# A change to a kernel

A Trainium2 kernel in raw Bass. Each change is traced through the code before it is run; then its result is given, and at the end why.

## The inputs

From the reference program:

~~~python
D_MODEL = 1024
BATCH = 1
SEQ = 256
DEPTH = 2
D_MIX = D_MODEL
HG_HEADS = 4
HG_DK = 64
HG_DV = 64
HG_QK = HG_HEADS * HG_DK
HG_W = HG_HEADS * HG_DV
GD_HEADS = 4
GD_DK = 128
GD_DV = 128
GD_QK = GD_HEADS * GD_DK
GD_W = GD_HEADS * GD_DV
RG_W = D_MIX - HG_W - GD_W
RG_BLOCKS = 4
RG_BD = RG_W // RG_BLOCKS
RG_C = 8.0
CONV_W = 4
D_FF = 2816
CHUNK = 64
EPS = 1e-6
SPLIT_SIZES = (HG_QK, HG_QK, HG_W, HG_W, GD_QK, GD_QK, GD_W, GD_W, GD_HEADS, GD_HEADS, RG_W, RG_W)
SPLIT_POINTS = tuple(int(p) for p in np.cumsum(SPLIT_SIZES)[:-1])
N_IN = int(sum(SPLIT_SIZES))
DEPTH_2 = 1
PLE_DIM = 256
RET_HEADS = 4
RET_QK_DIM = 256
RET_V_DIM = 512
RET_CHUNK = 128
RET_ROPE_BASE = 10000.0
DIL_GROUPS = ((128, 1), (512, 4), (2048, 16))
DIL_SLOTS = 8
DIL_HEAD_DIM = 64
DIL_BLOCK = 128
ROPE_THETA = 500000.0
ROPE_DIM = DIL_HEAD_DIM // 4
D_FF_2 = 4 * D_MODEL
RET_QK_W = RET_HEADS * RET_QK_DIM
RET_V_W = RET_HEADS * RET_V_DIM
DIL_HEADS = len(DIL_GROUPS) * DIL_SLOTS
def setup_inputs(seed=0):
    out = dict(first_inputs(seed))
    for name, value in second_inputs(seed + 1).items():
        if name != "x":
            out[name + "_2"] = value
    return out
def setup_inputs(seed=0):
    import zlib
    import numpy as np
    out = dict(_drawn_inputs(seed))
    spreads = {}
    factors = {'hg_norm_w': 4.696,
     'gd_norm_w': 3.373,
     'rg_br': 6.645,
     'rg_bi': 4.56,
     'norm_ffn2': 3.65,
     'b_gate_2': 8.0,
     'g_post_mix_2': 4.082,
     'g_pre_mlp_2': 12.963,
     'g_post_mlp_2': 19.656,
     'g_pre_ple_2': 33.549,
     'b_ple_gate_2': 64.0,
     'g_post_ple_2': 25.806}
    for name, (base, spread) in spreads.items():
        noise = np.random.default_rng([zlib.crc32(name.encode()), seed]).standard_normal(out[name].shape)
        drawn = base * np.exp(spread * noise) if base else spread * noise
        out[name] = jnp.asarray(drawn.astype(out[name].dtype))
    for name, factor in factors.items():
        out[name] = (out[name] * factor).astype(out[name].dtype)
    return out
~~~

## The kernel

This version passes the check below. Parts that the changes do not touch are left out, as marked.

~~~python
from contextlib import ExitStack
import numpy as np
import concourse.bass as bass
from concourse import mybir
ALU = mybir.AluOpType
ACT = mybir.ActivationFunctionType
AX = mybir.AxisListType
F32 = mybir.dt.float32
F32R = mybir.dt.float32r
I32 = mybir.dt.int32
P = 128
T = 256
NT = T // P
# ... lines 14 to 17 left out
PC = 256
PANEL = KD * PC
# ... lines 20 to 26 left out
RET_H, RET_QK, RET_V = 4, 256, 512
# ... lines 28 to 92 left out
def build(nc, ap, out, stop_at=None):
    ctx = ExitStack()
    with ctx:
# ... lines 96 to 98 left out
        def sem(name):
            if name not in sems:
                sems[name] = ctx.enter_context(nc.semaphore(name))
            return sems[name]
# ... lines 103 to 125 left out
        acc = ctx.enter_context(nc.psum_tensor("acc", [P, KD * T], F32))
        colb4 = ctx.enter_context(nc.psum_tensor("colb", [P, 4, 2 * T], F32))
        colb, aux = colb4[:, 0:3, :], colb4[:, 3, :]
        bank = [acc[:, 512 * i:512 * i + 512] for i in range(4)]
# ... lines 130 to 197 left out
        rv = view(4096, NT, RET_H * RET_V)
# ... lines 199 to 210 left out
        dtok = arena[:, 9216:9216 + 8 * PC].rearrange("p (s j n) -> p s j n", s=2, j=NT)
# ... lines 212 to 241 left out
        acc_reader = [None]
        def panel(src, kt, ncols, kind, xop, ready, **more):
            nonlocal n_col, n_act, n_dve, n_row
            r = dict(p=len(panels), src=src, kt=kt, nc=ncols, kind=kind, xop=xop, ready=ready, **more)
            if kind != "row" and early[0]:
                n_scaled[0] += 1
                r.update(xop=g_op(early[1]["ops"]), ready=[], gained=count["fill"] if early[0] == EARLY else None, scaled=n_scaled[0],
# ... lines 249 to 268 left out
        def wide(w, c0, ready, dst, between=None, fn=ACT.Copy):
            nonlocal n_col, n_act
            for half in range(2):
                if half and between:
                    between()
                get = (lambda kk, half=half: u_op(4 * half + kk))
                r = dict(p=len(panels), src=w[:, 4 * half:4 * half + 4, c0:c0 + 2 * PC], kt=KD // 2, nc=2 * PC, kind="W",
                         xop=get, ready=ready, half=half, c=n_col, by="act", dst=dst, fn=fn)
                panels.append(r)
                schedule.append(("panel", r))
            for m in range(NT):
                n_act += 1
                bank_users.append(("act", n_act))
                n_col += 1
            r["n"] = n_act
            return r
        def resident(w, xop, ready, dst):
            nonlocal n_col, n_act
            r = dict(p=len(panels), src=kpn(w), kt=2, nc=D, kind="P", xop=xop, ready=ready, c=n_col, by="act", dst=dst,
# ... lines 288 to 296 left out
        def step(name, **more):
            schedule.append((name, dict(panel=len(panels), nx=count["x"], op=len(ops), **more)))
# ... lines 299 to 318 left out
        def x_update(kind, **more):
            count["x"] += 1
            step("x_update", kind=kind, group=count["group"], first=0, **more)
            if kind in ("half", "whole"):
                acc_reader[0] = ("x_updated", 4 * count["x"])
            if kind == "post":
                count["normed"] += 1
                acc_reader[0] = ("acc_normed", 4 * count["normed"])
        def operand(src, ready):
            r = dict(r=len(ops), src=src, ready=ready)
# ... lines 329 to 337 left out
        def row_gemm_panel(w, i, r, first, last, base=None, woven=False, by_token=False):
            if r is not None:
                ready = [("op_ready", r["r"] + 1)]
                r["panel"] = len(panels)
                get = op_tiles(r)
            else:
                ready = base[0]
                get = (lambda kk, i=i: base[1](2 * i + kk))
            if first and acc_reader[0]:
                ready = ready + [acc_reader[0]]
            p = panel(kpn(w)[:, 2 * i:2 * i + 2, :], 2, D, "row", get, ready, first=first, last=last, woven=woven, by_token=by_token)
# ... lines 349 to 355 left out
        def two_banks(r, c0, pair):
            a = 0 if (c0 % 3 == 0) == (pair == 0) else 2
            r.update(both=n_both[0], banks=slice(a, a + 2),
                     free=[n for n in range(c0 - 3, c0) if n % 3 in (a, a + 1)] if r["c"] - c0 < 2 else None)
            n_both[0] += 1
            last_both[r["c"]] = n_both[0]
        def ffn(layer, gain, gate, up, down):
            f = pre_norm(gain, KD * layer)
            n = D_FF // PC
            todo = None
            first_both = None
            for i in range(n):
                g = panel(kpn(gate)[:, :, i * PC:(i + 1) * PC], KD, PC, "A", u_op, [("u_ready", 4 * f)],
# ... lines 369 to 379 left out
                u = panel(kpn(up)[:, :, i * PC:(i + 1) * PC], KD, PC, "A", u_op, [], by="dve",
# ... lines 381 to 395 left out
        def mixer(l):
            f = pre_norm("norm_mix", KD * l)
            w = kpn(ap["w_in"][l])
            ready = [("u_ready", 4 * f)]
            def cp(c0, n, kind, evac, by="act", **more):
                return panel(w[:, :, c0:c0 + n], KD, n, kind, u_op, ready, by=by, evac=evac, **more)["n"]
            def y_operand(i, ready):
                r = operand(u32[:, 2 * i:2 * i + 2, :].rearrange("p a b -> p (a b)"), [ready])
# ... lines 404 to 406 left out
            def gd_panel(i, **more):
                return cp(1024 + i * PC, PC, "A",
                          ("tap", gd_in[:, 2 * i:2 * i + 2, 3:], qkv[:, 2 * i:2 * i + 2, :], 48 * l + 36 + 2 * i), **more)
            b = cp(RGX0, PC, "A", ("copy", rg_in[:, :, 3:], 0))
            e = gd_panel(0)
            step("rg_conv", l=l, evac=b)
            def held(c0, dst):
                return panel(w[:, :, c0:c0 + PC], KD, PC, "A", u_op, ready, by="act", evac=("silu", dst), evac_later=True)
            f = cp(256, PC, "A", ("sigmoid", hf), split_first=True)
# ... lines 416 to 447 left out
            for n in range(4):
                step("hg_exponents", l=l, n=n)
            step("hg_q", l=l, evac=q["n"])
            d = cp(RGX0 + PC, PC, "A", ("gelu", rgate))
            step("rg_sweep", l=l)
            step("hg_powers", l=l, n=0)
            step("gd_x0", l=l)
            e = cp(512, PC, "B", ("copy", hv, 0), next_later=True)
            for n in (1, 2, 3):
                step("hg_powers", l=l, n=n)
            step("hg_first", l=l)
            step("rg_end", l=l, evac=d)
            n = 0
            for i in range(1, 7):
                step("gd_y", l=l, i=i)
                for half in range(2):
                    if n < 9 and (half == 0 or i <= 3):
                        step("hg_level", l=l, n=n, evac=e)
                        n += 1
                    if half == 0:
                        step("gd_z", l=l, i=i)
                    if n <= 9 and (half == 0 or i <= 3) and n + 3 < 8:
                        step("hg_exponents", l=l, n=n + 3)
                if i == 1:
                    y_rg = operand(u32[:, 6:8, :].rearrange("p a b -> p (a b)"), [("rg_y", l + 1)])
                    step("op_hi", r=y_rg)
                if i == 4:
                    step("op_lo", r=y_rg)
            acc_reader[0] = ("gd_solved", 2 * l + 2)
            woven = row_gemm_panel(ap["w_out"][l], 3, y_rg, True, False, woven=True)
            step("hg_out", l=l, woven=woven)
            step("gd_chunks", l=l)
            y_hg = y_operand(0, ("hg_y", l + 1))
            step("gd_norm", l=l)
            row_gemm_panel(ap["w_out"][l], 0, y_hg, False, False)
            tail_c[l] = n_col
            ready = [("gd_orstd", 2 * l + 1)]
            step("gd_out", l=l, i=0)
            y_gd = y_operand(1, ("gd_out", 2 * l + 1))
            e = cp(2560 + PC, PC, "A", ("silu", z[:, 2:4, :]))
            step("gd_out", l=l, i=1, evac=e)
            row_gemm_panel(ap["w_out"][l], 1, y_gd, False, False)
            y_gd = y_operand(2, ("gd_out", 2 * l + 2))
            row_gemm_panel(ap["w_out"][l], 2, y_gd, False, True)
            x_update("whole")
        for l in range(DEPTH):
            ffn(l, "norm_ffn1", ap["ffn1_gate"][l], ap["ffn1_up"][l], ap["ffn1_down"][l])
            if stop_at == "ffn1":
                break
            mixer(l)
            if stop_at == "mix":
                break
            ffn(l, "norm_ffn2", ap["ffn2_gate"][l], ap["ffn2_up"][l], ap["ffn2_down"][l])
            if stop_at == "layer":
                break
        def second_block():
            f = pre_norm("final_mix_2", 0, root="final_root")
            count["x"] += 1
            w = kpn(ap["w_in_2"][0])
            ready = [("u_ready", 4 * f)]
            def cp(c0, kind, evac):
                return panel(w[:, :, c0:c0 + PC], KD, PC, kind, u_op, ready, by="act", evac=evac)["n"]
            step("ret_tables", f=f)
            step("load_p")
            for i in range(8):
                e = cp(i * PC, "A", ("copy", rqk[:, 2 * i:2 * i + 2, :], 0))
                if i == 1:
                    step("final_squares")
                if i == 3:
                    step("final_strips")
                if i == 4:
                    step("final_total")
                if i == 5:
                    step("final_x")
                if i == 6:
                    step("ret_sines")
            step("rope", evac=e)
            step("dil_tables")
            for i in range(4):
                g = wide(w, 4096 + 2 * i * PC, ready, rg[:, :, 2 * i * PC:2 * (i + 1) * PC], fn=ACT.Silu)["n"]
# ... lines 528 to 535 stand in the diff
                for i in range(2):
                    r = operand(rt_banks[h][i], [("ret_turned", 2 * h + i + 1)])
# ... lines 538 to 555 stand in the diff
            ret_rows(0, 1)
            ret_turn(2)
            step("ret_values", h=3, evac=e)
            ret_rows(1, 0)
            ret_rows(1, 1)
            ret_turn(3)
            step("dil_sines")
            for h in (2, 3):
                for i in range(2):
                    ret_rows(h, i)
            step("ya")
            acc_reader[0] = ("ya_ready", 1)
            base = 6144
            for i in range(6):
                r = wide(w, base + 2 * i * PC, ready, dtok[:, i % 2, :, :])
                r["tok"] = i
                step("dil_rope", i=i, evac=r["n"])
                if i:
                    step("dil_turn", i=2 * i - 2)
                    step("dil_turn", i=2 * i - 1)
            for i in range(3):
                if i == 2:
                    step("dil_first", units=(0, 1))
                e = wide(w, base + 3072 + 2 * i * PC, ready, av[:, :, 2 * i * PC:2 * (i + 1) * PC],
                         (lambda: step("dil_first", units=(2, 3))) if i == 2 else None)["n"]
                if i == 0:
                    step("dil_turn", i=10)
                    step("dil_turn", i=11)
            step("dil", evac=e)
            for i in range(4):
                r = panel(w[:, :, 10752 + i * PC:10752 + (i + 1) * PC], KD, PC, "A", u_op, [], by="act",
                          evac=("gate_bias", act_t[:, i % 2, :], "b_gate_2", 2 * i, i), in_dil=i == 0)
                step("gate_ya", i=i, evac=r["n"])
                if i == 1:
                    step("dil_end")
                if i == 2:
                    rs = [operand(u32[:, 2 * j:2 * j + 2, :].rearrange("p a b -> p (a b)"), [("dil_ot", j + 1)]) for j in range(2)]
                    for o in rs:
                        step("op_hi", r=o)
                        step("op_lo", r=o)
            for i in range(2):
                row_gemm_panel(ap["w_dil_out_2"][0], i, rs[i], i == 0, i == 1)
            step("yb")
            acc_reader[0] = ("yb_ready", 4)
            rs_dil = len(ops)
            rs = []
            for i in range(4):
                e = cp(11776 + i * PC, "A", ("gate_bias", sga[:, 2 * i:2 * i + 2, :], "b_gate_2", KD + 2 * i, None))
                step("mixed", i=i, evac=e, dil_op=rs_dil)
                r = operand(u32[:, 2 * i:2 * i + 2, :].rearrange("p a b -> p (a b)"), [("mixed_ready", i + 1)])
                step("op_hi", r=r)
                step("op_lo", r=r)
                rs.append(r)
            for i in range(4):
                if i == 3:
                    p_op = operand(p32[:, :, :].rearrange("p a b -> p (a b)"), [("p_loaded", 16)])
                    step("op_hi", r=p_op)
                    step("op_lo", r=p_op)
                row_gemm_panel(ap["w_o_2"][0], i, rs[i], i == 0, i == 3)
            n = norm_sum("acc")
            p_op["panel"] = len(panels)
            resident(ap["w_ple_in_2"][0], op_tiles(p_op), [("op_ready", p_op["r"] + 1)], ple_e)
            x_update("post", norm=n, gain="g_post_mix_2")
            if stop_at == "mix2":
                return
            f = pre_norm("g_pre_mlp_2", 0)
            todo = []
            for i in range(16):
                panel(kpn(ap["w_up_2"][0])[:, :, i * PC:(i + 1) * PC], KD, PC, "A", u_op,
                      [("u_ready", 4 * f)], by="act", evac=("relu", len(ops)))
                step("relu2", r=len(ops), evac=n_act)
                if i >= 3:
                    if i == 15:
                        step("acc_turn", n=count["turn"])
                    row_gemm_panel(ap["w_down_2"][0], i - 3, todo.pop(0), i == 3, False, by_token=i < 15)
                    if i == 14:
                        acc_out()
                r = operand(hid[:, len(ops) % 2, :], [("hid_ready", i + 1)] + [("panel_used", len(panels) + 1)] * (i == 0))
                todo.append(r)
                for o in todo if i == 1 else [r] if i else []:
                    step("op_hi", r=o)
# ... lines 637 to 644 left out
            for i in range(4):
                e = panel(kpn(ap["w_ple_gate_2"][0])[:, :, i * PC:(i + 1) * PC], KD, PC, "A", u_op,
# ... lines 647 to 682 left out
        def chunk_of(v, b):
            return v[:, 2 * PC * b:2 * PC * b + 2 * PC]
# ... lines 685 to 860 left out
        def _(pe):
            def mm(o, a, b, start=True, stop=True):
                return pe.matmul(o, a, b, start=start, stop=stop, skip_group_check=True)
            def row_part(r, part):
                wh = split_view(w_hi, r).rearrange("p (k n) -> p k n", k=r["kt"])
                wl = split_view(w_lo, r).rearrange("p (k n) -> p k n", k=r["kt"])
                op_ready = dict(r["ready"]).get("op_ready")
                if part == 1:
                    pe.wait_ge(sem("w_lo_ready"), r["p"] + 1)
                if part == 2 and op_ready:
                    pe.wait_ge(sem("op_ready"), op_ready)
                for kk in range(r["kt"]):
                    xh, xl = r["xop"](kk)
                    for i in range(4 if r["by_token"] else 0):
                        last = mm(bank[i], (xh, xh, xl)[part][:, P * (i // 2):P * (i // 2) + P],
                                  (wh, wl, wh)[part][:, kk, 2 * T * (i % 2):2 * T * (i % 2) + 2 * T],
                                  r["first"] and part == 0 and kk == 0, False)
                    for m in range(0 if r["by_token"] else KD):
                        last = mm(acc[:, T * m:T * m + T], (wh, wl, wh)[part][:, kk, P * m:P * m + P], (xh, xh, xl)[part],
                                  r["first"] and part == 0 and kk == 0 and m % 2 == 0, False)
                return last
            def col_part(r, part, b, stop=False):
                w = split_view((w_hi, w_hi, w_lo)[part], r).rearrange("p (k n) -> p k n", k=r["kt"])
                u_ready = dict(r["ready"]).get("u_ready")
                if r["p"] < 2:
                    if part != 1:
                        first_ready(pe, ("hi", "", "lo")[part], r["p"], b)
                elif part == 2 and b == 0:
                    pe.wait_ge(sem("w_lo_ready"), r["p"] + 1)
                if part == 1 and b == 1 and r.get("half") == 1 and r["p"] > 1:
                    parts_sum(r)
                if r.get("gained") and part == 1:
                    pe.wait_ge(sem("gained"), 4 * (r["gained"] - 1) + b + 1)
                if u_ready and part < 2:
                    pe.wait_ge(sem(("u_hi_ready", "u_ready")[part]), u_ready - 3 + b)
                for kk in (2 * b, 2 * b + 1):
                    if r.get("gained") and part == 0:
                        if kk == 0 and r.get("first_half"):
                            pe.wait_ge(sem("g_first"), r["first_half"])
                        elif kk == 1 or kk % 2 == 0:
                            pe.wait_ge(sem("g_hi_ready"), 4 * (r["gained"] - 1) + b + 1)
                    xh, xl = r["xop"](kk)
                    xo = (xh, xl, xh)[part]
                    for m in range(max(r["nc"] // P, 1)):
                        o, m_ = col_bank(r)[:, T * m:T * m + T], slice(P * m, P * m + P)
                        pair = (w[:, kk, m_], xo) if r["kind"] == "A" else (xo[:, m_], w[:, kk, :])
                        last = mm(o, *pair, part == 0 and kk == 0 and m == 0, stop and kk == 2 * b + 1)
                return last
            def two_bank_panel(r):
                if r["free"]:
                    for n in r["free"]:
                        evacuated(pe, n)
                else:
                    pe.wait_ge(sem("both_added"), r["both"] - 1)
                for name, v in r["ready"]:
                    pe.wait_ge(sem(name), v)
                o = colb4[:, r["banks"], :]
                wh, wl = (split_view(w, r).rearrange("p (k n) -> p k n", k=KD) for w in (w_hi, w_lo))
                pe.wait_ge(sem("w_hi_ready"), r["p"] + 1)
                for kk in range(KD):
                    for m in range(2):
                        mm(o[:, m, :].rearrange("p (a t) -> p a t", t=T), wh[:, kk, P * m:P * m + P], u_both[:, :, kk, :], kk == 0, False)
                pe.wait_ge(sem("w_lo_ready"), r["p"] + 1)
                for kk in range(KD):
                    for m in range(2):
                        last = mm(o[:, m, 0:T], wl[:, kk, P * m:P * m + P], u_hi[:, kk, :], False, kk == KD - 1)
                last.then_inc(sem("panel_used"), 1)
            def strips(o, n, b):
                pe.wait_ge(sem("sq_ready"), 4 * (n - 1) + b + 1)
                for kk in (2 * b, 2 * b + 1):
                    g = slice(32 * (kk % 4), 32 * (kk % 4) + 32)
                    last = mm(o[g, :], ones[:, 0:32], sq[:, kk, :], kk < 4, kk >= 2)
                return last
            def first_strips(b):
                pe.wait_ge(sem("sq_ready"), b + 1)
                for kk in (2 * b, 2 * b + 1):
                    g = slice(32 * (kk % 4), 32 * (kk % 4) + 32)
                    last = mm(aux[g, 0:T], ones[:, 0:32], sq[:, kk, :], kk < 4, kk >= 4)
                return last
            def gemm(r):
                p = r["p"]
                if r.get("in_dil"):
                    return
                if "both" in r:
                    two_bank_panel(r)
                    return
                late = ("u_ready", "op_ready")
                for name, v in r["ready"]:
                    if name not in late:
                        pe.wait_ge(sem(name), v)
                ready = dict(r["ready"])
                op_ready = ready.get("op_ready")
                if r["kind"] not in ("row", "W", "P") and r["c"] >= 3:
                    col_bank_free(pe, r["c"] - 3)
                if p >= 2:
                    pe.wait_ge(sem("w_hi_ready"), p + 1)
                wh = split_view(w_hi, r).rearrange("p (k n) -> p k n", k=r["kt"])
                wl = split_view(w_lo, r).rearrange("p (k n) -> p k n", k=r["kt"])
                if r["kind"] == "row" and r["last"]:
                    pe.wait_ge(sem("w_lo_ready"), p + 1)
                    if op_ready:
                        pe.wait_ge(sem("op_ready"), op_ready)
                    for b in range(4):
                        for kk in range(r["kt"]):
                            xh, xl = r["xop"](kk)
                            for m in (2 * b, 2 * b + 1):
                                o, m_ = acc[:, T * m:T * m + T], slice(P * m, P * m + P)
                                mm(o, wh[:, kk, m_], xh, r["first"] and kk == 0 and m % 2 == 0, False)
                                mm(o, wh[:, kk, m_], xl, False, False)
                                last = mm(o, wl[:, kk, m_], xh, False, kk == r["kt"] - 1)
                        if b < 3:
                            last.then_inc(sem("acc_bank"), 1)
                elif r["kind"] == "row":
                    if op_ready:
                        pe.wait_ge(sem("op_hi_ready"), op_ready)
                    for part in range(1 if r["woven"] else 3):
                        last = row_part(r, part)
                    if r["woven"]:
                        return
                elif r["kind"] == "P":
                    pe.wait_ge(sem("w_lo_ready"), p + 1)
                    pe.wait_ge(sem("op_ready"), op_ready)
                    for i, o in enumerate([colb[:, (r["c"] + i) % 3, :] for i in range(3)] + [aux[:, :]]):
                        if i < 3:
                            col_bank_free(pe, r["c"] + i - 3)
                        else:
                            pe.wait_ge(sem("rstd_ready"), r["norm"])
                        for m in range(2):
                            for kk in range(2):
                                xh, xl = r["xop"](kk)
                                for part in range(3):
                                    last = mm(o[:, T * m:T * m + T], (wh, wh, wl)[part][:, kk, 2 * P * i + P * m:2 * P * i + P * m + P],
                                              (xh, xl, xh)[part], m == 0 and kk == 0 and part == 0, kk == 1 and part == 2)
                        if i < 3:
                            last.then_inc(sem("p_bank"), 1)
                elif r["kind"] == "W":
                    for ms in ((0, 1),) if r["half"] == 0 else ((0,), (1,)):
                        for part in range(3):
                            if part == 2:
                                pe.wait_ge(sem("w_lo_ready"), p + 1)
                            for m in ms:
                                if r["half"] == 0 and part == 0:
                                    col_bank_free(pe, r["c"] + m - 3)
                                o, m_ = colb[:, (r["c"] + m) % 3, :], slice(P * m, P * m + P)
                                for kk in range(r["kt"]):
                                    xh, xl = r["xop"](kk)
                                    last = mm(o, (xh, xl, xh)[part][:, m_], (wh, wh, wl)[part][:, kk, :],
                                              r["half"] == 0 and part == 0 and kk == 0,
                                              r["half"] == 1 and part == 2 and kk == r["kt"] - 1)
                        if ms == (0,):
                            last.then_inc(sem("wide_first"), 1)
                elif p < 2:
                    for b in range(4):
                        for part in ((0, 1, 2), (0, 2, 1))[p]:
                            last = col_part(r, part, b, b == 3)
                        if p == 0 and b < 3:
                            first_strips(b)
                        if p == 1 and b == 0:
                            parts_sum(r)
                else:
                    if r.get("by_chunk"):
                        for b in range(4):
                            col_part(r, 0, b)
                            col_part(r, 2, b)
                            if r.get("pair"):
                                if b == 0:
                                    col_bank_free(pe, r["pair"]["c"] - 3)
                                    pe.wait_ge(sem("w_hi_ready"), p + 2)
                                col_part(r["pair"], 0, b)
                        order = (1,)
                    elif r.get("paired"):
                        order = (1, 2)
                    else:
# ... lines 1034 to 1287 left out
            def ret_scores(r):
# ... lines 1289 to 1297 left out
                last.then_inc(sem("ret_scores"), 1)
            def ret_values(r):
# ... lines 1300 to 1302 left out
                if h == 0:
                    pe.wait_ge(sem(r["free"][0]), r["free"][1])
# ... lines 1305 to 1308 left out
                mm(y0, pr[:, 0:P], rv[:, 0, e]).then_inc(sem("ret_y"), 1)
                mm(y1, pr[:, P:T], rv[:, 0, e], True, False)
                mm(y1, pr[:, T:T + P], rv[:, 1, e], False, True).then_inc(sem("ret_y"), 1)
            def ret_turn(r):
                h = r["h"]
                if h == 2:
                    pe.wait_ge(sem("ret_p_ready"), RET_H)
                if h in (1, 3):
                    pe.wait_ge(sem("op_ready"), r["free"])
                pe.wait_ge(sem("ret_y_ready"), 2 * h + 2)
                for i in range(2):
                    for m in range(2):
                        for j in range(NT):
                            at = T * m + P * j
                            last = pe.transpose(rt_banks[h][i][:, at:at + P], ry[:, h % 2, j, P * (2 * i + m):P * (2 * i + m) + P], ident)
                    last.then_inc(sem("ret_turned"), 1)
            def dil_turn(r):
# ... lines 1326 to 1331 left out
                for j in range(NT):
                    d = dtok[:, i // 2 % 2, j, PC * (i % 2):PC * (i % 2) + PC]
# ... lines 1334 to 1407 left out
            run = {"panel": gemm, "final_strips": final_strips, "final_total": final_total, "gate_copies": gate_copies, "acc_turn": acc_turn, "norm_sum": norm_sum, "gd_strips": gd_strips, "rn_spread": rn_spread, "rg_gates": rg_gates,
                   "spread": spread, "gd_scores": gd_scores, "gd_x0": gd_x0, "gd_y": gd_y, "gd_z": gd_z,
                   "hg_level": hg_level, "hg_out": hg_out, "gd_chunks": gd_chunks, "gd_norm": gd_norm, "ret_scores": ret_scores,
                   "ret_values": ret_values, "ret_turn": ret_turn, "dil_turn": dil_turn, "dil_first": dil_first, "dil": dil,
# ... lines 1412 to 1419 left out
        def _(act):
# ... lines 1421 to 1442 left out
            def act_t_free(n):
                if n >= 2:
                    name, v = ops[n - 2]["ready"][0]
# ... lines 1446 to 1461 left out
            def copy_half(r):
# ... lines 1463 to 1466 left out
                else:
                    act.wait_ge(sem("op_ready"), n - 1)
                    act.wait_ge(sem("op_hi_ready"), n - 1)
# ... lines 1470 to 1653 left out
            def op_hi_(r):
                r = r["r"]
                for name, v in r["ready"]:
# ... lines 1657 to 1816 left out
            def ret_values(r):
# ... lines 1818 to 1865 left out
            run = {"panel": panel, "later": later, "gate_copies": gate_copies, "norm_sum": norm_sum, "final_squares": final_squares, "final_total": final_total, "acc_out": acc_out_, "ple_square": ple_square, "op_hi": op_hi_, "setup": setup, "gate_rows": gate_rows,
                   "gd_conv": gd_conv, "gd_ss": gd_ss, "rg_gates": rg_gates, "rg_scan": rg_scan, "spread": spread,
                   "hg_ln": hg_ln, "gate_exp": gate_exp, "v_silu": v_silu, "hg_powers": hg_powers, "hg_exponents": hg_exponents, "gd_x0": gd_x0, "gd_y": gd_y, "gd_z": gd_z, "hg_out": hg_out,
                   "gd_chunks": gd_chunks, "gd_norm": gd_norm, "ret_sines": ret_sines, "ret_values": ret_values,
# ... lines 1870 to 1876 left out
        def _(dve):
# ... lines 1878 to 1907 left out
            def panel(r):
# ... lines 1909 to 1931 left out
                if what[0] == "h":
# ... lines 1933 to 1937 left out
                    elif n >= 2:
                        dve.wait_ge(sem("op_hi_ready"), n - 1)
                        dve.wait_ge(sem("op_ready"), n - 1)
# ... lines 1941 to 1944 left out
            def relu2(r):
                dve.wait_ge(sem("act_evac"), r["evac"])
                n = r["r"]
                dve.wait_ge(sem("op_hi_ready"), n - 1)
                dve.wait_ge(sem("op_ready"), n - 1)
                tt(hid[:, n % 2, :], act_t[:, n % 2, :], act_t[:, n % 2, :], ALU.mult).then_inc(sem("hid_ready"), 1)
                split_lo_to(r["panel"] + 1)
            def op_lo_(r):
                r = r["r"]
                dve.wait_ge(sem("op_hi_ready"), r["r"] + 1)
# ... lines 1955 to 1958 left out
                tt(op_lo[:, s, :], src, op_hi[:, s, :].bitcast(F32), ALU.subtract).then_inc(sem("op_ready"), 1)
# ... lines 1960 to 2287 left out
            def ret_scores(r):
# ... lines 2289 to 2291 left out
                dve.wait_ge(sem("ret_scores"), h + 1)
                tt(rp[:, h, :], aux[:, 0:3 * P], dec[:, h, :], ALU.mult).then_inc(sem("ret_p_ready"), 1)
            def ret_values(r):
# ... lines 2295 to 2376 left out
            def mixed(r):
# ... lines 2378 to 2383 left out
                if i < 2:
                    dve.wait_ge(sem("op_hi_ready"), r["dil_op"])
                    dve.wait_ge(sem("op_ready"), r["dil_op"])
# ... lines 2387 to 2406 left out
            run = {"panel": panel, "norm_sum": norm_sum, "final_strips": final_strips, "final_x": final_x, "acc_out": acc_out_, "op_lo": op_lo_, "gained": gained, "x_update": x_update, "gate_rows": gate_rows,
# ... lines 2408 to 2410 left out
                   "ret_scores": ret_scores, "ret_values": ret_values, "ya": ya_,
# ... lines 2412 to 2463 left out
~~~

## The check

Each version is built for the chip and then run in the instruction-level simulator with its race detector on. The run must end, and the outputs must be finite and agree with the reference within bounds. A version can fail by a data race, a semaphore race, a deadlock, NaN or inf, wrong values, a read of memory that it has not written, or a refusal by the build. The simulator fills memory that was never written with NaN and refuses most reads of bytes that still belong to an earlier tile.

## Change 1, to the kernel above

~~~diff
--- before.py
+++ after.py
@@ -528,8 +528,8 @@
             rs = {}
             def ret_rows(h, i):
                 row_gemm_panel(ap["w_ret_out_2"][0], 2 * h + i, rs[h][i], h + i == 0, (h, i) == (RET_H - 1, 1))
-            def ret_wide(h):
-                return wide(w, 2048 + 2 * h * PC, ready, rv[:, :, 2 * h * PC:2 * (h + 1) * PC])["n"]
+            def ret_wide(h, between=None):
+                return wide(w, 2048 + 2 * h * PC, ready, rv[:, :, 2 * h * PC:2 * (h + 1) * PC], between)["n"]
             def ret_turn(h):
                 step("ret_turn", h=h, free=rs[h - 1][1]["r"] + 1 if h in (1, 3) else None)
                 rs[h] = []
@@ -538,18 +538,21 @@
                     step("op_hi", r=r)
                     step("op_lo", r=r)
                     rs[h].append(r)
-            step("ret_scores", h=0, evac=g)
+            def first_values():
+                step("ret_values", h=0, evac=e, free=acc_reader[0])
+                step("ret_scores", h=1)
+            def second_values():
+                ret_turn(0)
+                step("ret_values", h=1, evac=e)
+                step("ret_scores", h=2)
+            def second_turn():
+                ret_turn(1)
+                step("ret_scores", h=3)
             e = ret_wide(0)
-            step("ret_scores", h=1)
-            step("ret_values", h=0, evac=e, free=acc_reader[0])
-            e = ret_wide(1)
-            step("ret_scores", h=2)
-            ret_turn(0)
-            step("ret_values", h=1, evac=e)
-            e = ret_wide(2)
-            step("ret_scores", h=3)
-            ret_turn(1)
-            e = ret_wide(3)
+            step("ret_scores", h=0, evac=e)
+            e = ret_wide(1, first_values)
+            e = ret_wide(2, second_values)
+            e = ret_wide(3, second_turn)
             acc_reader[0] = ("op_ready", rs[1][1]["r"] + 1)
             ret_rows(0, 0)
             step("ret_values", h=2, evac=e)
~~~

### Trace

1. The diff in order.
   - Hunk 1: `ret_wide` gains `between` and passes it as the fifth argument of `wide`. It touches `rv`, the `colb` banks and the W panel pairs.
   - Hunk 2a: `first_values` holds `ret_values` h=0, then `ret_scores` h=1. `second_values` holds `ret_turn(0)`, values 1, scores 2. `second_turn` holds `ret_turn(1)`, then scores 3. These touch `aux`, `rp`, `ry`, `rt_banks`, `ret_p_ready`, `ret_y`, `ret_turned`, `op_ready`.
   - Hunk 2b: `ret_scores` h=0 moves behind wide 0, and its `evac` goes from `g` to `e`. The three closures now run between the halves of wides 1, 2 and 3.

2. Argument binding. `def wide(w, c0, ready, dst, between=None, fn=ACT.Copy)` takes `between` fifth, so `fn` remains Copy. In `wide`, `if half and between: between()` runs once, after the half 0 panel is appended and before the half 1 panel. For wide 0 it is None. This closes.

3. Which `e` do the closures see? `e = ret_wide(1, first_values)` assigns only on return. Inside `first_values`, `e` is still wide 0's `n`, the evacuation of `rv` columns 0:512, and values 0 reads head 0. Inside `second_values`, `e` is wide 1's `n`, and values 1 reads head 1. After wide 3, `e` covers wide 3, and values 2 and 3 take it as before. With n_act equal to N before wide 0, the values are N+2, N+4, N+6 and N+8. No closure waits for the evacuation of the panel pair it sits in, so no cycle arises there.

4. `free=acc_reader[0]` is now evaluated inside wide 1. `wide` never assigns `acc_reader`, and neither does any new step, so the same tuple is stored. `rs[h - 1][1]["r"] + 1` in `ret_turn(1)` needs `rs[0]` filled. `second_values` ran during wide 2, before wide 3, so it is. `acc_reader[0] = ("op_ready", rs[1][1]["r"] + 1)` comes after `second_turn`. This closes.

5. Order of the small steps. New: wide 0, S0, [half, V0, S1, half], [half, T0, V1, S2, half], [half, T1, S3, half]. V0 needs `rp` of head 0, and S0 precedes it. V1 needs S1, which sits in wide 1. V0 now comes before S1, where it came after. If its wait on `ret_p_ready` is head count h+1 the swap is harmless. That wait is left out of the print. The vector side increments `ret_p_ready` once per head, and `rp[:, h, :]` has a slot per head, so nothing printed ties head 0's product to head 1. T0 waits for `ret_y_ready` 2, supplied by V0's evacuation in the preceding wide. T1 waits for 4, supplied by V1's.

6. Are open accumulations in `colb` disturbed between the halves? Half 0 opens banks c%3 and (c+1)%3 with start true at `kk == 0`, and half 1 continues with start false. The Trainium skill's PSUM page says that a first matmul clears the bits of its whole bank in the quadrants written, so a start in those banks would lose partial sums. S1, S2 and S3 end in `aux`: `tt(rp[:, h, :], aux[:, 0:3 * P], ...)`. `aux` is `colb4[:, 3, :]`, a bank outside `colb[:, 0:3]`.

7. V0's `y0` and `y1` sit on left-out lines. For h=0 the wait is `sem(r["free"][0])`, the reader of `acc`, which points to `acc` banks. Do V1, T0 and T1 also use `acc`? `ret_turn` waits for `ret_p_ready` RET_H only at h=2, which is the wait needed when `aux` is the target. It has no `col_bank_free` call for h 0 or 1. `acc` holds no output sums until `ret_rows(0, 0)`, whose ready is `op_ready` of the last head 1 operand. In the earlier order T0 and T1 also ran with no printed wait for evacuation of the preceding wide, which fits only targets outside `colb`. The bank map itself is left out, so this rests on the printed waits.

8. Bank reuse inside the ret steps. T0 then V1 keep their relative order, and so do V0 then T0 and V1 then T1. T1 waits on `op_ready` of T0's second operand. That increment is from `op_lo_` in `second_values`, ahead of `second_turn` on the vector queue. S3 now follows T1: on the vector queue the order is op_lo, op_lo, S3, and on PE T1, S3. PE passes T1 without needing S3's product, so no ring forms.

9. Can the queues block each other between halves? At V0 in wide 1, PE has finished half 0, which needed hi and lo weights of panel p only. ScalarE and VectorE reach the V0 step after their panel p step. The evacuation of wide 1 belongs after half 1 (`wide_first` is incremented only with `ms == (0,)`, in half 1). PE's half 1 then waits for `w_hi_ready` and `w_lo_ready` at p+2. Those engines' work at V0 depends on PE's V0 matmuls, which are ahead of half 1. The same holds for T0: `op_hi_` waits `ret_turned`, raised by PE before half 1. The step's `panel=len(panels)` is the half 1 index, so splitting up to it asks for no weight slot held by an unissued panel beyond the usual lookahead. The kernel already places `dil_first` units (2, 3) in this position.

10. S0 moved behind wide 0. Does its PE wait hang? `evac=e` is N+2, raised by ScalarE after PE's wide 0. Formerly V0 waited for the same value before wide 1 began, so that value is reachable without wide 1. The aux bank has had no new user in between. This closes.

11. Did S0 on PE formerly keep the evacuation of wide 0 into `rv` behind `rope`? PE waited for rotated `rqk` before wide 0, and ScalarE waited for wide 0. Now that chain is gone. If `rope` scratch lies in arena 4096 to 8192, the order has to come from elsewhere. `step("rope")` is followed by four gate wides, eight panels. Wide 0's half 0 waits `w_lo_ready` at p+1. The lo splits are on the vector queue, whose FIFO the skill states; whether `rope` is on that queue too is left out. The depth of the split buffers and the arena map are left out. Reads of `rqk` by S0 carry a later evacuation wait than before, so they lose nothing.

12. Lifetime of `ry` and the operand slots. `ry[:, h % 2]` alternates, T0 precedes V2's write to slot 0, and T1 precedes V3's write to slot 1, as printed. Operand numbers are created in order T0's two, T1's two, and the four row panels consume them in the unchanged order. T1's op_hi and op_lo gain no new predecessor among row panels.

13. Weighing. Names, `evac` values, operand numbering and queue order all hold. The riskiest new accesses are the steps between W halves while two `colb` banks hold open sums; the `aux` read in the vector `ret_scores` and the `free` wait on the reader of `acc` close that. The lost order between S0 and the write of `rv` is the remaining possible race. The forecast is a pass, with a data race as the main alternative.

Verdict before the run: it passes the check (chance of passing: 82 in 100).

### Result

The version failed with a data race.

~~~text
PsumBankConflict: PSUM bank conflict (core 0): PE WRITE(acc) and the earlier DVE READ(acc) both use PSUM bank 2, partitions 0-31, and nothing orders them: the earlier instruction is DVE instruction #926 and engine PE is only synchronized with DVE instructions through #925.
Prior Instruction I-18736 : DVE TensorTensor wait:S[op_hi_ready]>=55 out=[dt.float32r@op_lo_set+1024:[[2048, 128], [1, 512]]] in=[dt.float32@acc_set+1024:[[2048, 128], [1, 512]], dt.float32@op_hi_set+1024:[[2048, 128], [1, 512]]] op=AluOpType.subtract  update:S[op_ready]++1
Current Instruction I-10411 :  PE Matmult out=[dt.float32@acc_set+1024:[[2048, 128], [1, 256]]] in=[dt.float32r@op_hi_set:[[2048, 128], [1, 256]], dt.float32r@w_hi_set+512:[[4096, 128], [1, 128]]] start_tensor_calc=True stop_tensor_calc=False tile_size=(128, 128) tile_position=(0, 0) 
~~~

## Trying a fix

The vector subtract #926 is `op_lo_` of operand 54 (`op_hi_ready` >= 55, slot 2), head 1's first: it reads `acc` bank 2. The PE write is `ret_rows(0, 0)`, part 0, m=4, operand 52 in slot 0, with start set. Its list is `("op_ready", 53)` plus `acc_reader`'s `("op_ready", 56)`; `gemm` skips that name as `late`, waits only for `op_hi_ready` 56, and waits for `op_ready` in part 2. Before the change all of wide 3 lay between; now `second_turn` sits inside wide 3, and half 1's lo split was likely issued ahead of the subtract. The repair must put both head 1 subtracts before part 0. `ret_p_ready` RET_H does: S3's product follows them on the vector queue, and the name is not late. The other printed `acc_reader` names are not late either.

~~~diff
--- before.py
+++ after.py
@@ -554,5 +554,5 @@
             e = ret_wide(2, second_values)
             e = ret_wide(3, second_turn)
-            acc_reader[0] = ("op_ready", rs[1][1]["r"] + 1)
+            acc_reader[0] = ("ret_p_ready", RET_H)
             ret_rows(0, 0)
             step("ret_values", h=2, evac=e)
~~~

PE now waits for head 3's product before the first start matmul. Both subtracts precede it, and each waited for its `op_hi_ready`, so ScalarE's reads of `acc` are ordered too. S3's scores are ahead on PE, so no ring forms. The row panel's own `op_ready` falls to 53, enough for operand 52. The wait also covers S3's read of `aux`. The remaining risk is a second fault in V2 or later, behind left-out waits. Chance of passing: 83 in 100.

The patched version passed the check.

The run confirms that the wait on `ret_p_ready` clears the conflict; the patched version was not run on a chip. It cures the fault. PE also waits for S3's product, which does not read `acc`, so that overlap with `ret_rows(0, 0)` is given up. "waits only for `op_hi_ready` 56" is false: before part 0 `gemm` also waits for `w_hi_ready` p+1. The early lo split is a guess at left-out lines.

## Why change 1 failed

The code's own wait rule decides: the subtract had to be ordered before part 0, by this wait or by another path. In a row panel that is not the last, `op_ready` is waited for only before part 2, and `op_hi_ready` before part 0 orders ScalarE's reads but not the vector subtract. The order before the change likely came from the `w_lo_ready` wait in wide 3's half 1, whose split was queued behind the subtracts.

A run on a chip could give wrong values, since the matmul may overwrite bank 2 before the subtract has read it. The Trainium skill's PSUM page gives `PSUM_COLLISION` for a TensorE write beside a VectorE read in one bank and quadrant.

The trace in hindsight. Step 4 closed `acc_reader[0] = ("op_ready", rs[1][1]["r"] + 1)` once it saw the assignment follow `second_turn`. Step 7 took it as the guard of `ret_rows(0, 0)`. Neither traced where PE waits on it, through `if name not in late`, `dict(r["ready"])` and `part == 2`.

For T1's `op_hi` and `op_lo`, step 12 asked only about new predecessors among row panels. It missed that half 0 of wide 3 had moved from after `ret_turn(1)` to before it. Step 9 mentioned the split lookahead without asking which vector work it no longer ordered. Step 13 cited the `free` wait, which guards V0 and not `ret_rows(0, 0)`, and put the one remaining race at `rv`, the `rope` question of step 11; the patched version keeps those lines and met no fault there.

To carry over. When a change moves panels from between a PSUM reader and the next matmul into that bank, find the wait, or the chain of waits and queue order, that puts the read before the first write. A listed `ready` entry does not by itself guard that write if its wait is deferred to a later part.
